# Strided attention: block-diagonal weights for the output product from group 8 on, with the Vector and Tensor loops each split in two

A Trainium2 kernel in Tile, reviewed for correctness before it was run.

## The reference

~~~python
import numpy as np
def setup_inputs():
    batch, heads, seq, dim = (8, 12, 1024, 64)
    return {'Q': np.random.randn(batch, heads, seq, dim).astype(np.float32), 'K': np.random.randn(batch, heads, seq, dim).astype(np.float32), 'V': np.random.randn(batch, heads, seq, dim).astype(np.float32), 'stride': 64}
def reference(Q: np.ndarray, K: np.ndarray, V: np.ndarray, stride: int) -> np.ndarray:
    batch, heads, seq, dim = Q.shape
    scale = 1.0 / np.sqrt(dim)
    result = np.zeros_like(V)
    for i in range(seq):
        attend_positions = np.arange(0, seq, stride)
        q = Q[:, :, i:i + 1, :].copy()
        k = K[:, :, attend_positions, :].copy()
        v = V[:, :, attend_positions, :].copy()
        scores = np.einsum('bhqd,bhkd->bhqk', q, k) * scale
        weights = np.exp(scores - np.max(scores, axis=-1, keepdims=True))
        weights = weights / (np.sum(weights, axis=-1, keepdims=True) + 1e-10)
        result[:, :, i, :] = np.einsum('bhqk,bhkd->bhqd', weights, v)[:, :, 0, :]
    return result.astype(np.float32)
import numpy as _np_drawn
_drawn = setup_inputs
def setup_inputs():
    _np_drawn.random.seed(228257001)
    return _drawn()
~~~

## The kernel before

This version passed the check below.

~~~python
import dataclasses
import math
from contextlib import ExitStack
import concourse.bass as bass
import concourse.tile as tile
from concourse import bass_utils, mybir
from concourse._compat import with_exitstack
FP32 = mybir.dt.float32
BF16 = mybir.dt.bfloat16
I16 = mybir.dt.int16
I32 = mybir.dt.int32
AF = mybir.ActivationFunctionType
ALU = mybir.AluOpType
def _ap_with(ap: bass.AP, new_ap, extra_offset: int = 0) -> bass.AP:
    return dataclasses.replace(
        ap, ap=[list(p) for p in new_ap], offset=ap.offset + extra_offset
    )
def _copy(nc, out: bass.AP, in_: bass.AP):
    sides = [
        mybir.BassSymbolicTensorAccessPattern(
            ap=side.ap, dtype=side.dtype, bass_ap=side,
            is_dma=True, for_custom_bir_dma=True,
        )
        for side in (in_, out)
    ]
    return nc.sync.add_instruction(
        mybir.InstDMACopy(
            name=nc.get_next_instruction_name(), engine=mybir.EngineType.SP,
            ins=sides[:1], outs=sides[1:], queue="qSPDynamicHW",
            mode="Copy",
        )
    )
class Program:
    ENGINES = ("PE", "DVE", "ACT", "POOL", "SP")
    def __init__(self, nc, tc):
        self.nc, self.tc, self.ops = nc, tc, []
        self.writer, self.readers = {}, {}
    def op(self, engine, fn, reads=(), writes=(), after=(), lane=None, gate=None, gates=(), looped=False, late=False, last=False):
        i = len(self.ops)
        deps, own = set(after), set()
        for k in reads:
            deps.add(self.writer.get(k))
            own.add(self.writer.get(k))
        for k in writes:
            deps.update(self.readers.get(k, ()))
            deps.add(self.writer.get(k))
            own.add(self.writer.get(k))
        deps.discard(None)
        for k in reads:
            self.readers.setdefault(k, []).append(i)
        for k in writes:
            self.writer[k], self.readers[k] = i, []
        self.ops.append(dict(
            engine=engine, fn=fn, lane=lane or engine, deps=deps, own=own,
            gate=gate, gates=gates, last=last, late=late, looped=looped or engine == "PE",
        ))
        return i
    def plan(self):
        known = {e: {} for e in self.ENGINES}
        before = {e: {} for e in self.ENGINES}
        signals = set()
        carriers = {}
        for i, o in enumerate(self.ops):
            if o["gate"]:
                carriers.setdefault(o["gate"], []).append(i)
        def learn(e, d):
            for k, v in self.ops[d]["done"].items():
                known[e][k] = max(known[e].get(k, -1), v)
        for i, o in enumerate(self.ops):
            e, waits, gate_waits = o["engine"], [], list(o["gates"])
            for gate, n in o["gates"]:
                assert carriers[gate][n - 1] < i, (i, gate, n)
                learn(e, carriers[gate][n - 1])
            for d in sorted(o["deps"], reverse=True):
                p = self.ops[d]
                if p["lane"] == e and (e == "PE" or d not in o["own"]):
                    continue
                if known[e].get(p["lane"], -1) >= d:
                    continue
                assert not o["looped"], ("needs more gates", i, e, d, p["lane"])
                while d is not None and self.ops[d]["gate"]:
                    later = (j for j in range(d + 1, i) if self.ops[j]["lane"] == p["lane"])
                    d = next(later, None)
                if d is None:
                    d = self.ops.index(p)
                    gate_waits.append((p["gate"], carriers[p["gate"]].index(d) + 1))
                else:
                    waits.append(d)
                learn(e, d)
            o["waits"], o["gates"] = waits, gate_waits
            signals.update(waits)
            done = dict(known[e])
            if o["lane"] == e:
                for k, v in before[e].items():
                    done[k] = max(done.get(k, -1), v)
                before[e] = done
            done[o["lane"]] = i
            o["done"] = done
        counts = {}
        for i, o in enumerate(self.ops):
            transfer = o["lane"] != o["engine"]
            o["step"] = 16 if transfer else int(i in signals or o["looped"] or o["last"])
            if o["gate"]:
                assert not transfer and i not in signals, (i, o)
                o["step"] = 0
            assert o["step"] or o["gate"] or not o["looped"], (i, o)
            if o["step"]:
                counts[o["lane"]] = counts.get(o["lane"], 0) + o["step"]
            o["count"] = counts.get(o["lane"], 0)
        return counts, list(carriers)
    def put(self, o, sems, gates, less):
        engine = self.engines[o["engine"]]
        for gate, n in o["gates"]:
            engine.wait_ge(gates[gate], n - less.get(gate, 0))
        for d in o["waits"]:
            p = self.ops[d]
            engine.wait_ge(sems[p["lane"]], p["count"])
        r = o["fn"]()
        if o["gate"]:
            r.then_inc(gates[o["gate"]], 1)
        elif o["step"]:
            r.then_inc(sems[o["lane"]], o["step"])
    def rest(self, sems, gates, less):
        for o in self.ops:
            if o["late"]:
                self.put(o, sems, gates, less)
    def emit(self, loops):
        nc = self.nc
        engines = self.engines = {
            "PE": nc.tensor, "DVE": nc.vector, "ACT": nc.scalar,
            "POOL": nc.gpsimd, "SP": nc.sync,
        }
        counts, names = self.plan()
        sems = {lane: nc.alloc_semaphore(f"at_{lane}") for lane in counts}
        gates = {name: nc.alloc_semaphore(f"gate_{name}") for name in names}
        with self.tc.tile_critical(no_gpsimd_drain=True):
            for o in self.ops:
                if not o["looped"] and not o["late"]:
                    self.put(o, sems, gates, {})
            nc.sync.wait_ge(sems["ACT"], counts["ACT"])
            for loop in loops:
                loop(sems, gates)
        stores = [(sems[lane], n) for lane, n in counts.items() if lane.startswith("out")]
        return stores, [*sems.values(), *gates.values()]
@with_exitstack
def kernel_body(
    ctx: ExitStack,
    tc: tile.TileContext,
    Q: bass.AP,
    K: bass.AP,
    V: bass.AP,
    stride: int,
    out: bass.AP,
):
    nc = tc.nc
    for engine in (nc.scalar, nc.vector):
        engine.addr_align(128, max_nops=0)
    B, H, S, D = Q.shape
    NK = S // stride
    scale = 1.0 / math.sqrt(D)
    P = 128
    HG = 4
    NG = B * H // HG
    NH = B * H
    NC = NG // 2
    SD = S * D
    NB = 16
    TURN = 2
    FIRST, LAST, ROUNDS = 2, 22, 4
    AHEAD = 3
    EPS = 1e-10
    assert NH == NG * HG == 96 and S == 1024 and D == 64 and NK == 16
    sb = ctx.enter_context(tc.tile_pool(name="sb", bufs=1))
    ps = ctx.enter_context(tc.tile_pool(name="ps", bufs=1, space=bass.MemoryType.PSUM))
    edge = sb.tile([P, 32], FP32, name="edge")
    k_all = sb.tile([P, NG, 2, 2, 32], BF16, name="k_all")
    identity = sb.tile([P, P], BF16, name="identity")
    perm_v = sb.tile([P, 2, 2, 2, 2, NK], BF16, name="perm_v")
    v_cur = sb.tile([P, 2, 4, D], BF16, name="v_cur")
    big = sb.tile([P, NB, 32 * D], FP32, name="big")
    qb = [sb.tile([P, 32 * D], BF16, name=f"qb{i}") for i in range(4)]
    qt = [sb.tile([P, 32 * D], BF16, name=f"qt{i}") for i in range(2)]
    s_t = [sb.tile([P, 32, NK], FP32, name=f"s_t{i}") for i in range(2)]
    ex = [sb.tile([P, 32, NK + 1], FP32, name=f"ex{i}") for i in range(2)]
    w_n = [sb.tile([P, 32, NK], BF16, name=f"w_n{i}") for i in range(2)]
    w_t = [sb.tile([P, 8, 64], BF16, name=f"w_t{i}") for i in range(2)]
    top = [sb.tile([P, 32], FP32, name=f"top{i}") for i in range(2)]
    total = [sb.tile([P, 32], FP32, name=f"total{i}") for i in range(2)]
    rec = [sb.tile([P, 32], FP32, name=f"rec{i}") for i in range(2)]
    v_all = sb.tile([P, NG, 4, D], BF16, name="v_all")
    k_cur = sb.tile([P, 2, 2, 5 * 32], BF16, name="k_cur")
    s_sel = sb.tile([P, 4], FP32, name="s_sel")
    spare, later = big[:, NB - 1], big[:, NB - 2]
    k_raw = spare[:, 0 : NC * D].rearrange("p (n d) -> p n d", d=D)
    v_raw = spare[:, NC * D : 2 * NC * D].rearrange("p (n d) -> p n d", d=D)
    later_bf = later.bitcast(BF16)
    k_bf, k_r, v_bf, v_rep, v_rep2 = [
        later_bf[:, i * NC * D : (i + 1) * NC * D].rearrange("p (n d) -> p n d", d=D) for i in range(5)
    ]
    sc_ps = [ps.tile([P, 512], FP32, name=f"sc{i}") for i in range(2)]
    o_ps = [ps.tile([P, 2, 512], FP32, name=f"o{i}") for i in range(2)]
    prog = Program(nc, tc)
    op = prog.op
    def load(g):
        n, b = 32, g % NB
        over = {NB - 1: ["k_raw", "v_raw"], NB - 2: ["k_bf0", "k_bf1", "k_r", "v_bf", "v_rep0", "v_rep1"]}
        op("SP", lambda: _copy(
            nc, big[:, b], _ap_with(Q, [[HG * SD // n, n], [1, HG * SD // n]], g * HG * SD),
        ), writes=[f"b{b}a", f"b{b}b"] + (over.get(g) or []), lane=f"q{b}")
    def store(g, n):
        b = g % NB
        op("SP", lambda: send(g, n), lane=f"out{b}",
           reads=[f"b{i % NB}{h}" for i in range(g, g + n) for h in "ab"])
    def send(g, n):
        o = big[:, g % NB : g % NB + n]
        return _copy(
            nc,
            _ap_with(out, [[16 * D, P], [2 * SD, 2 * n], [1, 16 * D]], g * HG * SD),
            _ap_with(o, [o.ap[0], [1, 1], [1, 32 * n * D]]),
        )
    def first_loads():
        def rows(name, tile_, src, i0, n, lane):
            op("SP", lambda: nc.sync.dma_start(tile_[:, i0 : i0 + n], _ap_with(
                src, [[stride * D, P], [2 * HG * SD, n], [1, D]], 2 * HG * SD * i0,
            )), writes=[name], lane=lane)
        op("SP", lambda: nc.sync.dma_start(big[:, 0], _ap_with(Q, [[32 * D, P], [1, 32 * D]])),
           writes=["b0a", "b0b"], lane="q0")
        rows("k_raw", k_raw, K, 0, NC, "out6")
        load(1)
        rows("v_raw", v_raw, V, 0, NC, "out7")
        for g in range(2, NB - 2):
            load(g)
    def constants():
        op("POOL", lambda: nc.gpsimd.memset(identity, 0.0), writes=["identity"])
        op("POOL", lambda: nc.gpsimd.affine_select(
            out=identity, in_=identity, compare_op=ALU.not_equal, fill=1.0, base=0,
            pattern=[[-1, P]], channel_multiplier=1,
        ), reads=["identity"], writes=["identity"])
        for c in range(2):
            op("POOL", lambda c=c: nc.gpsimd.tensor_copy(
                out=perm_v[:, c],
                in_=_ap_with(identity, [identity.ap[0], [16, 2], [0, 2], [32, 2], [1, NK]], 64 * c),
            ), reads=["identity"], writes=[f"perm{c}"])
        op("DVE", lambda: nc.vector.memset(k_all, 0.0), writes=["k_zero"])
        for i in range(2):
            op("DVE", lambda i=i: nc.vector.memset(ex[i], EPS), writes=[f"ex{i}"])
        op("DVE", lambda: nc.vector.memset(k_cur, 0.0), writes=["k_cur0", "k_cur1"])
        op("DVE", lambda: nc.vector.tensor_reduce(
            out=s_sel,
            in_=identity.rearrange("p (b e u k) -> p u e b k", b=2, e=2, u=2),
            op=ALU.max, axis=mybir.AxisListType.XY,
        ), reads=["identity"], writes=["s_sel"])
    def key_rows():
        op("ACT", lambda: nc.scalar.copy(k_bf[:, 0:6], k_raw[:, 0:6]), reads=["k_raw"], writes=["k_bf0"])
        op("POOL", lambda: nc.gpsimd.tensor_copy(out=k_bf[:, 6:], in_=k_raw[:, 6:]),
           reads=["k_raw"], writes=["k_bf1"])
        op("DVE", lambda: nc.vector.transpose(
            k_r.rearrange("p n d -> p (n d)").bitcast(I32), k_bf.rearrange("p n d -> p (n d)").bitcast(I32),
        ), reads=["k_bf0", "k_bf1"], writes=["k_r"])
    def keys(c, s, e):
        fn = nc.vector.tensor_copy if e == "DVE" else nc.scalar.copy
        src, b, u = 32 * (2 * c + s // 2), s % 2, s // 2
        op(e, lambda: fn(
            k_all[32 * s : 32 * s + 32, c::2, :, b, NK * u : NK * u + NK],
            k_r[src : src + 32].rearrange("p n (a k f) -> p a n f k", a=2, f=2)[:, b],
        ), reads=["k_r", "k_zero"], writes=[f"k{c}{s}"])
    def value_sums(n):
        for c in range(2):
            r = nc.tensor.matmul(
                o_ps[n][:, c, 0 : NC * D // 2],
                lhsT=perm_v[:, n].rearrange("p b e u k -> p (b e u k)"),
                rhs=v_bf[:, 6 * c : 6 * c + 6], start=True, stop=True,
            )
        return r
    def value_rows():
        op("POOL", lambda: nc.gpsimd.tensor_copy(out=v_bf, in_=v_raw), reads=["v_raw"],
           writes=["v_bf"], gate="stV")
        for n in range(2):
            op("PE", None, reads=["v_bf", f"perm{n}"],
               writes=[f"o{n}"], gates=[("stV", 1)])
    def value_copy(n):
        to = (v_rep, v_rep2)[n]
        op("ACT", lambda: nc.scalar.copy(
            to.rearrange("p (c n) d -> p c (n d)", c=2), o_ps[n][:, :, 0 : NC * D // 2],
        ), reads=[f"o{n}"], writes=[f"v_rep{n}"], gate="ev")
    def value_blocks(n, xs):
        rep = (v_rep, v_rep2)[n]
        for x in xs:
            if n == 0:
                op("DVE", lambda x=x: nc.vector.tensor_scalar(
                    out=v_all[:, n::2, x], in0=rep, scalar1=s_sel[:, x : x + 1], scalar2=None,
                    op0=ALU.mult,
                ), reads=[f"v_rep{n}", "s_sel"], writes=[f"v_all{n}{x}"])
            else:
                op("ACT", lambda x=x: nc.scalar.activation(
                    out=v_all[:, n::2, x], in_=rep, func=AF.Copy, bias=0.0, scale=s_sel[:, x : x + 1],
                ), reads=[f"v_rep{n}", "s_sel"], writes=[f"v_all{n}{x}"])
    half = 16 * D
    def cast_a(g):
        q, b = big[:, g % NB], qb[g % 4]
        op("ACT", lambda: nc.scalar.copy(b[:, half:], q[:, half:]),
           reads=[f"b{g % NB}{h}" for h in "ab"], writes=[f"qb{g % 4}1"])
    def cast_p(g):
        q, b = big[:, g % NB], qb[g % 4]
        op("POOL", lambda: nc.gpsimd.tensor_copy(out=b[:, 0:half], in_=q[:, 0:half]),
           reads=[f"b{g % NB}{h}" for h in "ab"] + [f"qb{g % 4}1"] * (g > FIRST), writes=[f"qb{g % 4}0"], gate="qp")
    def turn(g):
        return nc.vector.transpose(qt[g % 2].bitcast(I32), qb[g % 4].bitcast(I32))
    def turn_over(g, **how):
        op("DVE", lambda: turn(g), reads=[f"qb{g % 4}0", f"qb{g % 4}1"], writes=[f"qt{g % 2}"],
           gate="turned", gates=[("qp", g + 1)], **how)
    def place_k(g):
        n = 1 if g < 2 else 2
        gap = k_cur[:, 0, 0, 32:].bitcast(I32)
        op("POOL", lambda: nc.gpsimd.tensor_copy(
            out=_ap_with(gap, [gap.ap[0], [80, 2 * n], [32, 2], [1, 16]], 160 * (g % 2)),
            in_=k_all[:, g : g + n].rearrange("p g f b x -> p (g f) b x").bitcast(I32),
        ), reads=["k_zero"] + [f"k{i % 2}{s}" for i in range(g, g + n) for s in range(4)],
           writes=[f"k_cur{i % 2}" for i in range(g, g + n)], gate=None if g == 1 else "stK")
    def place_v(g):
        n = 1 if g < 2 else 2
        op("POOL", lambda: nc.gpsimd.tensor_copy(
            out=v_cur[:, g % 2 : g % 2 + n].rearrange("p g x d -> p (g x d)").bitcast(I32),
            in_=v_all[:, g : g + n].rearrange("p g x d -> p (g x d)").bitcast(I32),
        ), reads=[f"v_all{i % 2}{x}" for i in range(g, g + n) for x in range(4)],
           writes=[f"v_cur{i % 2}" for i in range(g, g + n)], gate=None if g == 1 else "stV")
    def scores(g):
        op("PE", None, reads=[f"qt{g % 2}", f"k_cur{g % 2}"], writes=[f"sc{g % 2}"],
           gates=[("turned", g + 1)] + [("stK", g // 2 + 1)] * (g % 2 == 0), gate="sc")
    def lay(g):
        return nc.vector.transpose(s_t[g % 2].rearrange("p n k -> p (n k)"), sc_ps[g % 2])
    def spread(g, **how):
        op("DVE", lambda: lay(g), reads=[f"sc{g % 2}"], writes=[f"s_t{g % 2}"],
           gate="own" if how.get("looped") else None, gates=[("sc", g + 1)], **how)
    def highest(g):
        return nc.vector.tensor_reduce(out=top[g % 2], in_=s_t[g % 2], op=ALU.max, axis=mybir.AxisListType.X)
    def maximum(g, **how):
        op("DVE", lambda: highest(g), reads=[f"s_t{g % 2}"], writes=[f"top{g % 2}"],
           gates=[("own", 2 * (g - FIRST) + 1)] if how.get("looped") else [], **how)
    def subtract(g):
        op("POOL", lambda: nc.gpsimd.tensor_tensor(
            out=s_t[g % 2], in0=s_t[g % 2],
            in1=top[g % 2].unsqueeze(2).to_broadcast([P, 32, NK]), op=ALU.subtract,
        ), reads=[f"s_t{g % 2}", f"top{g % 2}"], writes=[f"s_t{g % 2}"])
    def raise_(g):
        op("ACT", lambda: nc.scalar.activation(
            out=ex[g % 2][:, :, 0:NK], in_=s_t[g % 2], func=AF.Exp, bias=0.0, scale=scale,
        ), reads=[f"s_t{g % 2}"], writes=[f"ex{g % 2}"], gate="ex" if g < LAST - 1 else None)
    def sums(g):
        return nc.vector.tensor_reduce(out=total[g % 2], in_=ex[g % 2], op=ALU.add, axis=mybir.AxisListType.X)
    def add_up(g, **how):
        op("DVE", lambda: sums(g), reads=[f"ex{g % 2}"], writes=[f"total{g % 2}"],
           gate="own" if how.get("looped") else None, gates=[("ex", g + 1)] if g < LAST - 1 else [], **how)
    def inverse(g):
        return nc.vector.reciprocal(rec[g % 2], total[g % 2])
    def invert(g, **how):
        op("DVE", lambda: inverse(g), reads=[f"total{g % 2}"], writes=[f"rec{g % 2}"],
           gates=[("own", 2 * (g + 1 - FIRST) + 2)] if how.get("looped") else [], **how)
    def normalise(g):
        op("POOL", lambda: nc.gpsimd.tensor_tensor(
            out=_ap_with(w_n[g % 2], [w_n[g % 2].ap[0], [64, 8], [1, 2], [32, 2], [2, NK]]),
            in0=ex[g % 2][:, :, 0:NK].rearrange("p (t x u) k -> p t x u k", x=2, u=2),
            in1=rec[g % 2].rearrange("p (t x u) -> p t x u", x=2, u=2).unsqueeze(4).to_broadcast([P, 8, 2, 2, NK]),
            op=ALU.mult,
        ), reads=[f"ex{g % 2}", f"rec{g % 2}"], writes=[f"w_n{g % 2}"], gate="wn")
    def back(g):
        return nc.vector.transpose(
            w_t[g % 2].rearrange("p t m -> p (t m)").bitcast(I32),
            w_n[g % 2].rearrange("p n k -> p (n k)").bitcast(I32),
        )
    def weights_back(g, **how):
        op("DVE", lambda: back(g), reads=[f"w_n{g % 2}"], writes=[f"w_t{g % 2}"], gate="wt",
           gates=[("wn", g + 1)], **how)
    def outputs(g, h):
        op("PE", None, reads=[f"w_t{g % 2}", f"v_cur{g % 2}"], writes=[f"o{h}"],
           gates=[("ev", 2 * g + h + 1)] + [("wt", g + 1)] * (h == 0) + [("stV", g // 2 + 2)] * (h == g % 2 == 0))
    def evict(g, h):
        o = o_ps[h].rearrange("p c (t x d) -> p x (c t) d", t=2, d=D)
        to = big[:, g % NB].rearrange("p (x t d) -> p x t d", x=4, t=8)[:, :, 4 * h : 4 * h + 4]
        op("ACT", lambda: nc.scalar.copy(to, o), reads=[f"o{h}"], writes=[f"b{g % NB}{'ab'[h]}"],
           gate=None if g == NG - 1 or (g, h) == (NG - 3, 1) else "ev")
    first_loads()
    constants()
    key_rows()
    for s in range(4):
        keys(0, s, "DVE" if s < 2 else "ACT")
    place_k(0)
    cast_a(0)
    cast_p(0)
    for s in range(4):
        keys(1, s, "DVE")
    turn_over(0)
    value_rows()
    place_k(1)
    scores(0)
    value_copy(0)
    cast_a(1)
    cast_p(1)
    value_copy(1)
    cast_a(2)
    value_blocks(0, range(2))
    order = [("S", 0, 1), ("S", 1, 1)]
    for g in range(2, 10):
        order += [("S", g, 1), ("L", NB + g - 2, 1)]
    order += [("S", g, 2) for g in range(10, 22, 2)]
    def issue(done, flush=False):
        while order:
            kind, g, some = order[0]
            need = g + some - 1 if kind == "S" else g - NB + 1
            if not flush and need > done:
                return
            order.pop(0)
            if kind == "L":
                load(g)
            else:
                store(g, some)
    def on(f, g, *a, **how):
        if 0 <= g < NG:
            f(g, *a, **how)
    def next_keys(g):
        if g < NG:
            place_k(g)
        elif g < NG + AHEAD:
            op("POOL", lambda: nc.gpsimd.nop(), gate="stK")
    for n in range(NG + 4):
        how = dict(looped=FIRST <= n < LAST, late=n >= LAST)
        on(evict, n - 3, 1)
        if n - 3 == NG - 3:
            op("ACT", lambda: nc.scalar.nop(), reads=[f"b{(NG - 3) % NB}b"], gate="ev")
        if n < NG:
            spread(n, **how)
        if n == 0:
            maximum(n)
        on(turn_over, n + 1, **how)
        if n == 0:
            value_blocks(0, range(2, 4))
        elif n < NG:
            maximum(n, **how)
        on(add_up, n - 1, **how)
        on(weights_back, n - 2, **how)
        on(invert, n - 1, **how)
        if n == NG - 1:
            for g in range(AHEAD):
                op("DVE", lambda: nc.vector.nop(), gate="turned", late=True)
        if n % 2 and n > 1:
            next_keys(n + 1)
        on(cast_p, n + 2)
        if n % 2 == 0 and n > 2:
            on(place_v, n - 2)
        if n < NG:
            subtract(n)
        if n == 1:
            next_keys(n + 1)
        if n == 1 or n == 2:
            place_v(n - 1)
        on(normalise, n - 1)
        if n + 1 < NG + AHEAD:
            scores(n + 1)
        for h in range(2):
            on(outputs, n - 2, h)
        on(cast_a, n + 3)
        if n < NG:
            raise_(n)
        if n < 2:
            value_blocks(1, range(2 * n, 2 * n + 2))
        if n == 1:
            load(NB - 2)
            load(NB - 1)
        on(evict, n - 2, 0)
        issue(n - 3 if n + 3 < NG else n - 4)
    issue(NG, flush=True)
    def pe_stream(sems, gates):
        pe = nc.tensor
        def score_products(g):
            for e in range(2):
                for f in range(2):
                    r = pe.matmul(
                        sc_ps[g % 2], lhsT=k_cur[:, g % 2, f, 32 * (1 - e) : 32 * (1 - e) + P],
                        rhs=_ap_with(
                            qt[g % 2], [qt[g % 2].ap[0], [D, 8], [16 * D, 2], [2, 32]],
                            extra_offset=8 * D * e + f,
                        ),
                        start=e + f == 0, stop=e + f == 2,
                    )
            r.then_inc(gates["sc"], 1)
        def output_products(g, h):
            for t in range(4):
                for b in range(2):
                    rows = slice(64 * b, 64 * b + 64)
                    r = pe.matmul(
                        o_ps[h][rows, t // 2, 256 * (t % 2) : 256 * (t % 2) + 256],
                        lhsT=w_t[g % 2][rows, 4 * h + t],
                        rhs=v_cur[rows, g % 2].rearrange("p x d -> p (x d)"),
                        start=True, stop=True, tile_position=(64 * b, 64 * b),
                    )
            r.then_inc(sems["PE"], 1)
        pe.wait_ge(gates["stV"], 1)
        for n in range(2):
            value_sums(n).then_inc(sems["PE"], 1)
        for g in range(AHEAD):
            pe.wait_ge(gates["turned"], g + 1)
            if g % 2 == 0:
                pe.wait_ge(gates["stK"], g // 2 + 1)
            score_products(g)
        with pe.Fori(0, NG // TURN):
            for j in range(TURN):
                pe.wait_ge(gates["turned"], j + AHEAD + 1)
                if j:
                    pe.wait_ge(gates["stK"], (j + AHEAD) // 2 + 1)
                score_products(j + AHEAD)
                for h in range(2):
                    pe.wait_ge(gates["ev"], 2 * j + h + 1)
                    if h == 0:
                        pe.wait_ge(gates["wt"], j + 1)
                        if j == 0:
                            pe.wait_ge(gates["stV"], 2)
                    output_products(j, h)
            for name, n in (("turned", TURN), ("wt", TURN), ("ev", 2 * TURN), ("stK", 1), ("stV", 1)):
                pe.sem_inc(gates[name], -n)
    def dve_stream(sems, gates):
        dve = nc.vector
        with dve.Fori(0, (LAST - FIRST) // ROUNDS):
            for j in range(ROUNDS):
                g = FIRST + j
                dve.wait_ge(gates["sc"], g + 1)
                lay(g).then_inc(gates["own"], 1)
                dve.wait_ge(gates["qp"], g + 2)
                turn(g + 1).then_inc(gates["turned"], 1)
                dve.wait_ge(gates["own"], 2 * j + 1)
                highest(g).then_inc(sems["DVE"], 1)
                dve.wait_ge(gates["ex"], g)
                sums(g - 1).then_inc(gates["own"], 1)
                dve.wait_ge(gates["wn"], g - 1)
                back(g - 2).then_inc(gates["wt"], 1)
                dve.wait_ge(gates["own"], 2 * j + 2)
                inverse(g - 1).then_inc(sems["DVE"], 1)
            for name in ("sc", "qp", "ex", "wn"):
                dve.sem_inc(gates[name], -ROUNDS)
            dve.sem_inc(gates["own"], -2 * ROUNDS)
        prog.rest(sems, gates, {name: LAST - FIRST for name in ("sc", "qp", "ex", "wn")})
    pending, sems = prog.emit([dve_stream, pe_stream])
    with tc.tile_critical(sync_engine=mybir.EngineType.Pool, no_gpsimd_drain=True) as landed:
        for sem, n in pending:
            nc.gpsimd.wait_ge(sem, n)
        nc.clear_and_free_semaphores(sems)
    tc.no_sync_barrier()
    end = send(NG - 2, 2)
    tc.declare_no_dep(end.ins, landed, reason="waits for the older stores alone")
_INS = ['Q', 'K', 'V', 'stride']
_OUTS = [((8, 12, 1024, 64), 'float32')]
_NUMBERS = {'stride': 64}
def kernel(**inputs):
    import numpy as _np
    import concourse.bacc as _bacc
    import concourse.tile as _tile
    from concourse import mybir as _mybir
    from concourse.bass_utils import run_bass_kernel_spmd as _run
    nc = _bacc.Bacc("TRN2", target_bir_lowering=False, num_devices=1)
    arrays, args = {}, []
    for name in _INS:
        if name in _NUMBERS:
            args.append(_NUMBERS[name])
            continue
        a = _np.ascontiguousarray(inputs[name])
        if a.dtype.kind in "iu":
            a = a.astype(_np.int64)
        arrays[f"in_{name}_dram"] = a
        args.append(nc.dram_tensor(f"in_{name}_dram", a.shape, _mybir.dt.from_np(a.dtype), kind="ExternalInput").ap())
    for i, (shape, dtype) in enumerate(_OUTS):
        dt = _mybir.dt.from_np(_np.dtype(dtype))
        args.append(nc.dram_tensor(f"out_{i}_dram", shape, dt, kind="ExternalOutput").ap())
    with _tile.TileContext(nc) as tc:
        kernel_body(tc, *args)
    r = _run(nc, [arrays], core_ids=[0])
    got = tuple(r.results[0][f"out_{i}_dram"] for i in range(len(_OUTS)))
    return got[0]
~~~

## The change

From group 8 on, the output product becomes one 128-row, 128-column matmul per row block instead of two 64×64 tiled ones, which halves the output matmuls for those groups. The transposed weights go into a zeroed tile `w_b` whose two 64-partition halves land in opposite column blocks, so the full-array product equals the two separate ones. The Vector and Tensor streams are each split into two consecutive hardware loops, one per layout. The Vector loop body drops from four rounds to two so that both bodies stay small.

~~~diff
--- before.py
+++ after.py
@@ -165,9 +165,9 @@
     NC = NG // 2
     SD = S * D
     NB = 16
     TURN = 2
-    FIRST, LAST, ROUNDS = 2, 22, 4
+    FIRST, MID, LAST, ROUNDS = 2, 10, 22, 2
     AHEAD = 3
     EPS = 1e-10
     assert NH == NG * HG == 96 and S == 1024 and D == 64 and NK == 16
     sb = ctx.enter_context(tc.tile_pool(name="sb", bufs=1))
@@ -183,8 +183,9 @@
     s_t = [sb.tile([P, 32, NK], FP32, name=f"s_t{i}") for i in range(2)]
     ex = [sb.tile([P, 32, NK + 1], FP32, name=f"ex{i}") for i in range(2)]
     w_n = [sb.tile([P, 32, NK], BF16, name=f"w_n{i}") for i in range(2)]
     w_t = [sb.tile([P, 8, 64], BF16, name=f"w_t{i}") for i in range(2)]
+    w_b = [sb.tile([P, 8, 2, 64], BF16, name=f"w_b{i}") for i in range(2)]
     top = [sb.tile([P, 32], FP32, name=f"top{i}") for i in range(2)]
     total = [sb.tile([P, 32], FP32, name=f"total{i}") for i in range(2)]
     rec = [sb.tile([P, 32], FP32, name=f"rec{i}") for i in range(2)]
     v_all = sb.tile([P, NG, 4, D], BF16, name="v_all")
@@ -244,8 +245,10 @@
         op("DVE", lambda: nc.vector.memset(k_all, 0.0), writes=["k_zero"])
         for i in range(2):
             op("DVE", lambda i=i: nc.vector.memset(ex[i], EPS), writes=[f"ex{i}"])
         op("DVE", lambda: nc.vector.memset(k_cur, 0.0), writes=["k_cur0", "k_cur1"])
+        for i in range(2):
+            op("DVE", lambda i=i: nc.vector.memset(w_b[i], 0.0), writes=[f"w_b{i}"])
         op("DVE", lambda: nc.vector.tensor_reduce(
             out=s_sel,
             in_=identity.rearrange("p (b e u k) -> p u e b k", b=2, e=2, u=2),
             op=ALU.max, axis=mybir.AxisListType.XY,
@@ -367,13 +370,24 @@
         return nc.vector.transpose(
             w_t[g % 2].rearrange("p t m -> p (t m)").bitcast(I32),
             w_n[g % 2].rearrange("p n k -> p (n k)").bitcast(I32),
         )
+    def back_blocks(g):
+        for b in range(2):
+            rows = slice(64 * b, 64 * b + 64)
+            r = nc.vector.transpose(
+                w_b[g % 2][rows, :, b].bitcast(I32),
+                w_n[g % 2][rows].rearrange("p n k -> p (n k)").bitcast(I32).rearrange("p (t m) -> p t m", t=8),
+            )
+        return r
+    def weights(g):
+        return f"w_b{g % 2}" if g >= MID - 2 else f"w_t{g % 2}"
     def weights_back(g, **how):
-        op("DVE", lambda: back(g), reads=[f"w_n{g % 2}"], writes=[f"w_t{g % 2}"], gate="wt",
+        fn = back_blocks if g >= MID - 2 else back
+        op("DVE", lambda: fn(g), reads=[f"w_n{g % 2}"], writes=[weights(g)], gate="wt",
            gates=[("wn", g + 1)], **how)
     def outputs(g, h):
-        op("PE", None, reads=[f"w_t{g % 2}", f"v_cur{g % 2}"], writes=[f"o{h}"],
+        op("PE", None, reads=[weights(g), f"v_cur{g % 2}"], writes=[f"o{h}"],
            gates=[("ev", 2 * g + h + 1)] + [("wt", g + 1)] * (h == 0) + [("stV", g // 2 + 2)] * (h == g % 2 == 0))
     def evict(g, h):
         o = o_ps[h].rearrange("p c (t x d) -> p x (c t) d", t=2, d=D)
         to = big[:, g % NB].rearrange("p (x t d) -> p x t d", x=4, t=8)[:, :, 4 * h : 4 * h + 4]
@@ -493,51 +507,62 @@
                         rhs=v_cur[rows, g % 2].rearrange("p x d -> p (x d)"),
                         start=True, stop=True, tile_position=(64 * b, 64 * b),
                     )
             r.then_inc(sems["PE"], 1)
+        def output_blocks(g, h):
+            for t in range(4):
+                r = pe.matmul(
+                    o_ps[h][:, t // 2, 256 * (t % 2) : 256 * (t % 2) + 256],
+                    lhsT=w_b[g % 2][:, 4 * h + t].rearrange("p b m -> p (b m)"),
+                    rhs=v_cur[:, g % 2].rearrange("p x d -> p (x d)"),
+                    start=True, stop=True,
+                )
+            r.then_inc(sems["PE"], 1)
         pe.wait_ge(gates["stV"], 1)
         for n in range(2):
             value_sums(n).then_inc(sems["PE"], 1)
         for g in range(AHEAD):
             pe.wait_ge(gates["turned"], g + 1)
             if g % 2 == 0:
                 pe.wait_ge(gates["stK"], g // 2 + 1)
             score_products(g)
-        with pe.Fori(0, NG // TURN):
-            for j in range(TURN):
-                pe.wait_ge(gates["turned"], j + AHEAD + 1)
-                if j:
-                    pe.wait_ge(gates["stK"], (j + AHEAD) // 2 + 1)
-                score_products(j + AHEAD)
-                for h in range(2):
-                    pe.wait_ge(gates["ev"], 2 * j + h + 1)
-                    if h == 0:
-                        pe.wait_ge(gates["wt"], j + 1)
-                        if j == 0:
-                            pe.wait_ge(gates["stV"], 2)
-                    output_products(j, h)
-            for name, n in (("turned", TURN), ("wt", TURN), ("ev", 2 * TURN), ("stK", 1), ("stV", 1)):
-                pe.sem_inc(gates[name], -n)
+        for groups, products in ((MID - 2, output_products), (NG - MID + 2, output_blocks)):
+            with pe.Fori(0, groups // TURN):
+                for j in range(TURN):
+                    pe.wait_ge(gates["turned"], j + AHEAD + 1)
+                    if j:
+                        pe.wait_ge(gates["stK"], (j + AHEAD) // 2 + 1)
+                    score_products(j + AHEAD)
+                    for h in range(2):
+                        pe.wait_ge(gates["ev"], 2 * j + h + 1)
+                        if h == 0:
+                            pe.wait_ge(gates["wt"], j + 1)
+                            if j == 0:
+                                pe.wait_ge(gates["stV"], 2)
+                        products(j, h)
+                for name, n in (("turned", TURN), ("wt", TURN), ("ev", 2 * TURN), ("stK", 1), ("stV", 1)):
+                    pe.sem_inc(gates[name], -n)
     def dve_stream(sems, gates):
         dve = nc.vector
-        with dve.Fori(0, (LAST - FIRST) // ROUNDS):
-            for j in range(ROUNDS):
-                g = FIRST + j
-                dve.wait_ge(gates["sc"], g + 1)
-                lay(g).then_inc(gates["own"], 1)
-                dve.wait_ge(gates["qp"], g + 2)
-                turn(g + 1).then_inc(gates["turned"], 1)
-                dve.wait_ge(gates["own"], 2 * j + 1)
-                highest(g).then_inc(sems["DVE"], 1)
-                dve.wait_ge(gates["ex"], g)
-                sums(g - 1).then_inc(gates["own"], 1)
-                dve.wait_ge(gates["wn"], g - 1)
-                back(g - 2).then_inc(gates["wt"], 1)
-                dve.wait_ge(gates["own"], 2 * j + 2)
-                inverse(g - 1).then_inc(sems["DVE"], 1)
-            for name in ("sc", "qp", "ex", "wn"):
-                dve.sem_inc(gates[name], -ROUNDS)
-            dve.sem_inc(gates["own"], -2 * ROUNDS)
+        for rounds, turn_back in ((MID - FIRST, back), (LAST - MID, back_blocks)):
+            with dve.Fori(0, rounds // ROUNDS):
+                for j in range(ROUNDS):
+                    g = FIRST + j
+                    dve.wait_ge(gates["sc"], g + 1)
+                    lay(g).then_inc(gates["own"], 1)
+                    dve.wait_ge(gates["qp"], g + 2)
+                    turn(g + 1).then_inc(gates["turned"], 1)
+                    dve.wait_ge(gates["own"], 2 * j + 1)
+                    highest(g).then_inc(sems["DVE"], 1)
+                    dve.wait_ge(gates["ex"], g)
+                    sums(g - 1).then_inc(gates["own"], 1)
+                    dve.wait_ge(gates["wn"], g - 1)
+                    turn_back(g - 2).then_inc(gates["wt"], 1)
+                    dve.wait_ge(gates["own"], 2 * j + 2)
+                    inverse(g - 1).then_inc(sems["DVE"], 1)
+                for name in ("sc", "qp", "ex", "wn"):
+                    dve.sem_inc(gates[name], -ROUNDS)
+                dve.sem_inc(gates["own"], -2 * ROUNDS)
         prog.rest(sems, gates, {name: LAST - FIRST for name in ("sc", "qp", "ex", "wn")})
     pending, sems = prog.emit([dve_stream, pe_stream])
     with tc.tile_critical(sync_engine=mybir.EngineType.Pool, no_gpsimd_drain=True) as landed:
         for sem, n in pending:
~~~

## The check

The check is the build for the chip, then a run in the instruction-level simulator with its race detector on. The run must end, and the outputs must be finite and agree with the reference within bounds. The ways it can end:

A. it passes
B. a data race: two accesses to the same memory (SBUF, PSUM or DRAM) that nothing orders, a PSUM bank conflict among them
C. a semaphore race: a wait that different increments can meet, or an increment or clear that is not ordered with a wait and can change what the wait sees
D. deadlock or hang: instructions wait on each other for ever, whether the build finds the cycle, the simulator stops, or the run times out
E. NaN or inf turns up in an output or on the way
F. wrong values: finite, but they differ from the reference by more than the check allows
G. a read of memory that was never written or still holds another tile's data, or an access out of bounds
H. the build refuses the kernel: no space, an operand or instruction that the hardware rules do not allow, or a check of the builder such as low-precision accumulation
I. the chip stops the program with an error

## The review, before the run

**Trip counts, Vector.** `(MID - FIRST, back), (LAST - MID, back_blocks)` gives 8 and 12 rounds, so 4 and 6 trips of `ROUNDS` = 2. The first loop handles g = 2..9 and turns back groups 0..7. The second handles g = 10..21 and turns back 8..19. Groups 20..23 come from `prog.rest`, where `weights_back` picks `back_blocks` because g >= 8. Parity `g % 2` survives because `ROUNDS` is even.

**Trip counts, Tensor.** 8 // 2 = 4 trips cover outputs 0..7, and 16 // 2 = 8 trips cover 8..23. Scores continue through index 26, as before. The producer and the consumer both switch layout at group 8.

**Semaphores.**
- `sc`, `qp`, `ex`, `wn` drop by 2 in each of 10 trips, 20 in total. This equals the `LAST - FIRST` passed to `rest`.
- `own` gains four per trip (two `lay`, two `sums`). The last round waits for `2 * j + 2` = 4 before `inverse`, so the -4 finds every increment landed and the next trip starts at 0.
- On PE, `turned`, `wt`, `ev`, `stK` and `stV` keep their decrements per two groups. The split falls on a trip boundary, so the residues carry over.
- `back_blocks` returns only its second transpose, so `wt` rises once per group. The late path does the same through `put`.

**`w_b` ordering.**
- The memset and the transposes are both on DVE, and the plan wants a completion wait for a same-engine write after write. `weights_back(8)` waits for `("wn", 9)`. `normalise(8)` itself waited for `invert(8)`, far behind the memset, so the dependency is known and `assert not o["looped"]` does not fire.
- Write after PE read: `weights_back(g)` reuses the buffer of `outputs(g-2)`. For g up to 21, in the same round DVE waited for `sc` of group g+2. PE issues `score_products(g+2)` after the outputs of g-2, so those reads are over.
- The first of the two transposes has no increment. DVE completes in order, and the plan already relies on this: one wait covers several earlier `keys` writes for `place_k`.
- `w_n` is overwritten by `normalise(g+2)`, which waits for `invert(g+2)`, issued after both transposes of g.

**Layout.**
- `w_b[rows, :, b]` viewed as I32 is [64, 8, 32] with step 64. The source is [64, 256] split into [64, 8, 32].
- Blocks are 32×32 and each half starts on a multiple of 32, so block t goes where `w_t[:, t]` held it.
- `rearrange("p b m -> p (b m)")` is contiguous and [128, 128]. Output partition 64b+m matches the old `rows` slice.
- The off-diagonal blocks are zeroed over the whole tile and never written again. `place_v` fills all 128 partitions of `v_cur`, so zero never meets NaN.

**PSUM.** Each output is 256 fp32 columns in one bank. Two matmuls share a bank, both with `start=True, stop=True`. The Trainium skill's "PSUM — Partial Sum Buffer" says a start clears written-bits and leaves data, so here a one-matmul group cannot harm its neighbour, which is a one-matmul group too and has nothing left to accumulate. `evict` still waits on the PE count, which rises once per `outputs` op.

**Space.** `w_b` adds 4 KiB per partition, for about 190 KiB in all. The Trainium skill's "SBUF — State Buffer" gives about 208 KiB usable.

**Operand rules.** Each transpose has one input, with input and output starting on the same partition (0 or 64). Bitcasting a multi-dimensional access pattern has a precedent in `place_k`. The other transposes here take two-dimensional operands, so a strided three-dimensional output is new. Streaming in element order makes it equivalent, but the builder's acceptance is not shown by earlier code.

**Numerics.** The new terms are exact zeros added in fp32.

**Least trust:** `back_blocks`, for its three-dimensional strided transpose output and its single increment for two instructions.

Chances: A 0.85, B 0.04, C 0.02, D 0.02, E 0.01, F 0.02, G 0.01, H 0.03, I 0.00.

Forecast: A.

## The result

The version failed with a data race.

~~~text
RaceCondition: Single-core race (core 0)
WRITE(qb3_72) without proper synchronization with prior op READ(qb3_72) which is DVE instruction #41, but this WRITE is only synchronized with DVE instructions through #38.
Prior Instruction I-636 : DVE StreamTranspose wait:S[gate_qp]>=4 out=[dt.int32@qt1_74_set:[[1024, 128], [1, 1024]]] in=[dt.int32@qb3_72_set:[[1024, 128], [1, 1024]]]  update:S[gate_turned]++1
Current Instruction I-266 : ACT TensorCopy wait:S[at_q7]>=16 out=[dt.bfloat16@qb3_72_set+1024:[[2048, 128], [1, 1024]]] in=[dt.float32@big_68_set+15360:[[32768, 128], [1, 1024]]]  update:S[at_ACT]++1
~~~

## The repair

A later version passed the same check. Against the failing version:

~~~diff
--- before.py
+++ after.py
@@ -153,8 +153,7 @@
     out: bass.AP,
 ):
     nc = tc.nc
-    for engine in (nc.scalar, nc.vector):
-        engine.addr_align(128, max_nops=0)
+    nc.scalar.addr_align(128, max_nops=0)
     B, H, S, D = Q.shape
     NK = S // stride
     scale = 1.0 / math.sqrt(D)
@@ -166,7 +165,7 @@
     SD = S * D
     NB = 16
     TURN = 2
-    FIRST, MID, LAST, ROUNDS = 2, 10, 22, 2
+    FIRST, MID, LAST, ROUNDS = 2, 10, 22, 4
     AHEAD = 3
     EPS = 1e-10
     assert NH == NG * HG == 96 and S == 1024 and D == 64 and NK == 16
~~~

## Which parts matter

Each of these was run through the same check:

- only the part of the repair at lines 156 to 157 (from `for engine in (nc.scalar, nc.vector):`) of the failing version: failed with a data race, as before
- only the part of the repair at lines 169 to 169 (from `FIRST, MID, LAST, ROUNDS = 2, 10, 22, 2`) of the failing version: passed the check

## Why

The fault is `ROUNDS` = 2 in `FIRST, MID, LAST, ROUNDS = 2, 10, 22, 2`. The loop body is built once per `j`, with `g = FIRST + j`, so its tile addresses are fixed and every trip of `dve.Fori` uses them again. A body that repeats is therefore correct only if `ROUNDS` is a multiple of every buffer rotation inside it.

Most tiles in the body rotate by two, but `turn` reads `qb[g % 4]`, and `qb` is built with `for i in range(4)`. With two rounds the body contains only `turn(3)` and `turn(4)`, which read `qb[3]` and `qb[0]`. Trip 1 should read `qb[1]` and `qb[2]` for groups 5 and 6, but it reads `qb[3]` and `qb[0]` again.

The message can be counted out. Take the DVE data instructions in order, starting from 1.
- The four memsets of `k_all`, `ex` and `k_cur` and `w_b`'s two come to six: `k_all` (1), `ex` (2, 3), `k_cur` (4), `w_b` (5, 6). Then come `s_sel` (7), the `k_r` transpose (8), six `keys` copies (9 to 14), `turn(0)` (15) and two `value_blocks` (16, 17).
- Iteration n = 0 gives 18 to 22, and n = 1 gives 23 to 27.
- Trip 0 has two rounds of six, 28 to 39. `turn(3)` is #29, `back(1)` is #38 and `inverse(2)` is #39.
- Trip 1 opens with `lay` (#40) and the `turn` of `qb[3]` (#41).

The writer in the message has source offset 15360 = 7 × 2048 + 1024. That is the second half of slot 7, which `cast_a(7)` writes into `qb[3]`. `Program.plan` believes that the last DVE reader of that half is `turn_over(3)`, #29.

On ACT, `evict(1, 1)` comes before `cast_a(7)`. It waits for `outputs(1, 1)`, and PE had waited for `wt` = 2, which is `back(1)`, #38. So ACT is known to be after #38, #29 is covered, and the plan adds no further wait. The unplanned read at #41 is covered by nothing, as the tool says.

The order is not the only damage. The ten turns of the odd trips (groups 5, 6, 9, 10, 13, 14, 17, 18, 21 and 22) read the wrong `qb` tile. Adding a wait before `cast_a(7)` would leave those groups with another group's queries (not run).

`ROUNDS` = 4 removes the fault. The body then traces `turn(3)` to `turn(6)`, which covers all four tiles. The two loops make 8 / 4 = 2 and 12 / 4 = 3 trips, and `MID - FIRST` = 8 keeps the phase modulo four at the start of the second loop. This cures the fault, because plan and program now name the same tiles.

The part runs decide the rest. The `ROUNDS` line alone passed. The `addr_align` line alone failed with the race as before, so it has nothing to do with the fault.

The evidence does not show the output values of the failing version, since the race stopped it first. The count assumes that the tool numbers only data instructions. Both of its numbers fit that count exactly.

## On a chip

It would do harm on a chip: the instructions themselves name the wrong `qb` tile on every odd trip, so ten groups would use wrong queries whatever the timing, and `cast_a` could also overwrite a tile while it is being read. This rests on the code; nothing was run on a chip.

## The review in hindsight

The step that fell short is "Parity `g % 2` survives because `ROUNDS` is even." The sentence is true, but it covers tiles with two copies, and the review let it stand for every tile in the Vector loop.

Two lines show a tile that it does not cover: `qb = [sb.tile([P, 32 * D], BF16, name=f"qb{i}") for i in range(4)]` and `return nc.vector.transpose(qt[g % 2].bitcast(I32), qb[g % 4].bitcast(I32))`. The review never names `qb`. Listing the index of every tile used by `lay`, `turn`, `highest`, `sums`, `back` and `inverse` would have shown one period of four against a body of two.

"The first loop handles g = 2..9" hid this as well. It counts logical groups, while the body is built only for g = 2 and 3. Writing out trip 1 with the traced tiles would have given `qb[3]` where group 5 needs `qb[1]`.

The semaphore counts in the review do not bear on the fault. Its least trust went to `back_blocks`, which the repaired version keeps unchanged.

## What to carry to other kernels

When the unroll of a hardware loop changes, list every buffer that the body indexes and require the unroll to be a multiple of each rotation, not only of the commonest one. Where a loop is split, require each start to have the same phase for all of them. Write out the second trip with the tiles the body was built with: a plan that tracks logical iterations can be consistent while the emitted loop reads other tiles.
